# A change to a kernel

A Trainium2 kernel in raw Bass. Each change is traced through the code before it is run; then its result is given, and at the end why.

## The inputs

From the reference program:

~~~python
D_MODEL = 1024
BATCH = 1
SEQ = 256
DEPTH = 1
GRID_W = 64
CTX_LEN = 256
EPS = 1e-6
DN_HEADS = 4
DN_DK = 128
DN_DV = 128
DN_KEY = DN_HEADS * DN_DK
DN_VAL = DN_HEADS * DN_DV
DN_CONV = 3
CHUNK = 64
SC_WIDTH = 512
SC_CONV = 3
FN_GROUPS = 4
FN_GROUP_DIM = 128
FN_WIDTH = FN_GROUPS * FN_GROUP_DIM
N_BRANCH = 3
D_FF = ((8 * D_MODEL // 3 + 255) // 256) * 256
IN_SIZES = (2 * DN_KEY + DN_VAL, DN_VAL, 4 * DN_HEADS, 3 * SC_WIDTH, FN_WIDTH)
N_IN = 2 * DN_KEY + DN_VAL + DN_VAL + 4 * DN_HEADS + 3 * SC_WIDTH + FN_WIDTH
DEPTH_2 = 2
HEAD_DIM = 64
ROPE_BASE = 10000.0
CHUNK_2 = 128
D_RET = D_MODEL // 2
D_MLSTM = D_MODEL // 2
H_RET = D_RET // HEAD_DIM
H_MLSTM = D_MLSTM // HEAD_DIM
CONV_W = 3
AB_IN = 4 * D_RET + 4 * D_MLSTM + 4 * H_MLSTM
AB_SPLITS = tuple(int(s) for s in np.cumsum([D_RET] * 4 + [D_MLSTM] * 4))
H_ATTN = D_MODEL // HEAD_DIM
H_KV = 4
GQA_G = H_ATTN // H_KV
WINDOW = 128
BLK = 128
ATTN_IN = D_MODEL + 2 * H_KV * HEAD_DIM
def setup_inputs(seed=0):
    out = dict(first_inputs(seed))
    for name, value in second_inputs(seed + 1).items():
        if name != "x":
            out[name + "_2"] = value
    return out
def setup_inputs(seed=0):
    import zlib
    import numpy as np
    out = dict(_drawn_inputs(seed))
    spreads = {}
    factors = {'ctx': 12.032,
     'c_ctx': 20.693,
     'norm1_g': 6.198,
     'dn_a_log': 2.978,
     'dn_onorm_g': 35.307,
     'b_gate': 8.0,
     'norm2_g': 8.0,
     'final_g': 2.683,
     'norm_w_2': 5.555,
     'ret_norm_w_2': 8.0,
     'mlstm_conv_b_2': 64.0,
     'mlstm_norm_w_2': 46.26,
     'attn_q_norm_w_2': 21.458,
     'attn_k_norm_w_2': 8.0,
     'attn_sink_2': 8.0}
    for name, (base, spread) in spreads.items():
        noise = np.random.default_rng([zlib.crc32(name.encode()), seed]).standard_normal(out[name].shape)
        drawn = base * np.exp(spread * noise) if base else spread * noise
        out[name] = jnp.asarray(drawn.astype(out[name].dtype))
    for name, factor in factors.items():
        out[name] = (out[name] * factor).astype(out[name].dtype)
    return out
~~~

## The kernel

This version passes the check below. Parts that the changes do not touch are left out, as marked.

~~~python
import numpy as np
import concourse.bass as bass
import concourse.mybir as mybir
F32 = mybir.dt.float32
F32R = mybir.dt.float32r
ALU = mybir.AluOpType
ACT = mybir.ActivationFunctionType
AX = mybir.AxisListType
P = 128
D = 1024
KD = D // P
L = 256
T = 2 * L
# ... lines 14 to 18 left out
BANKS = 8
# ... lines 20 to 24 left out
MODS_FIRST = 9
EPS = 1e-6
# ... lines 27 to 51 left out
ALL_POOL = ("z", "scc", "sx", "sb", "fn", "mg", "mv", "mo")
def make_plan():
    tile, chunks, entries, entry_of, fences = {}, [], [], {}, []
    def add(*key):
        tile[key] = len(tile)
# ... lines 57 to 62 left out
    def entry(words, keys):
# ... lines 64 to 68 left out
        by = 1 if keys[0][0] in ALL_POOL else len(entries) % 2
        nth = sum(e["by"] == by for e in entries) + 1
        entries.append({"chunk": len(chunks) - 1, "off": off, "words": words, "by": by, "nth": nth})
    def split(name, i, keys, words=KD * P):
# ... lines 73 to 94 left out
    mods = [0]
    def mod(count=1):
        for _ in range(count):
            n = mods[0]
            if n < MODS:
                chunk("mod", n)
                direct([("modrow", n)])
            if 0 < n <= MODS:
                add("modcol", n - 1)
# ... lines 104 to 109 stand in the diff
                norm(early)
# ... lines 111 to 126 stand in the diff
    split("w_ba", 0, [("ba", 0)])
    for j in range(6, 16):
# ... lines 129 to 196 left out
        split("w_o", j, [("wo", 2 * j), ("wo", 2 * j + 1)])
    norm("a2")
# ... lines 199 to 205 stand in the diff
        split("w_ab", j, [(what, i), (what, i + 1)])
    for i in range(4):
# ... lines 208 to 266 left out
        split("w_abo", j, [("abo", 2 * j), ("abo", 2 * j + 1)])
    norm("b2")
# ... lines 269 to 275 stand in the diff
        add("akss", i)
    for i in range(2):
# ... lines 278 to 309 left out
def build(nc, dram, out):
# ... lines 311 to 313 left out
    words = [0]
    def sb(name, shape, at=None, dt=F32):
        n = int(np.prod(shape[1:]))
        start = words[0] if at is None else at
        assert start + n <= limit, (name, start + n, limit)
        if at is None:
            words[0] += n
        return nc.alloc_sbuf_tensor_at(name, list(shape), dt, offset=base + 4 * start)
# ... lines 322 to 326 left out
    phase_at = words[0]
    c1 = sb("const_1", [P, NC1])
    words[0] = phase_at + max(NC1, NC2)
    modrow_at = words[0]
    modrow = sb("modrow", [P, 2, 256])
    mods = sb("mods", [P, 3, 48, 2])
    coef = sb("coef", [P, 6, KD, 2])
    tiny_at = words[0]
# ... lines 335 to 341 stand in the diff
    h_hi = sb("h_hi", [P, KD, T], dt=F32R)
    h_lo = sb("h_lo", [P, KD, T], dt=F32R)
    arena = words[0]
# ... lines 345 to 347 left out
    def CA(name):
        a, b = CALL[name]
        return call[:, a:b]
    def K1(name):
        a, b = C1[name]
        return c1[:, a:b]
    ident = CA("ident")
    sqh = sb("sqh", [P, KD, T], h_at)
    sqh2 = sb("sqh2", [P, KD, T], arena)
    hraw = sb("hraw", [P, 4, T], arena + 16384)
# ... lines 358 to 362 left out
    a2 = arena + 12288
# ... lines 364 to 398 left out
    c2 = sb("const_2", [P, NC2], phase_at)
# ... lines 400 to 411 left out
    qd = sb("qd", [P, 2, 4, P], arena + 5120)
# ... lines 413 to 419 stand in the diff
    cb2 = sb("cb2", [P, 3, 520], arena + 18432)
# ... lines 421 to 453 left out
    ps = nc.alloc_psum_tensor("ps", [P, BANKS, 512], F32)
    psum_full = nc.alloc_semaphore("psum_full")
    bank_free = [nc.alloc_semaphore(f"bank_free{i}") for i in range(BANKS)]
# ... lines 457 to 463 left out
    def sem(name):
        if name not in named:
            named[name] = nc.alloc_semaphore(name)
        return named[name]
    def full(eng, *key):
        eng.wait_ge(psum_full, tile[key] + 1)
    def evacuated(eng, *key):
        eng.wait_ge(bank_free[tile[key] % BANKS], tile[key] // BANKS + 1)
    def bank(*key):
        return ps[:, tile[key] % BANKS, :]
    def free(ins, *key):
        ins.then_inc(bank_free[tile[key] % BANKS], 1)
    def chunk_landed(eng, n):
        eng.wait_ge(landed[n % RAW], 16 * (n // RAW + 1))
    def entry_split(eng, e):
        eng.wait_ge(lo_ready[entries[e]["by"]], entries[e]["nth"])
# ... lines 480 to 493 left out
        def link(ins):
            own[who] += 1
            ins.then_inc(s, 1)
            eng.wait_ge(s, own[who])
# ... lines 498 to 502 left out
    def softplus_act(act, link, name, r, midway=None):
        act.wait_ge(sem(name + "_x"), 1)
        link(nc.scalar.activation(r[:, 1, :], r[:, 0, :], ACT.Abs))
        nc.scalar.activation(r[:, 1, :], r[:, 1, :], ACT.Exp, scale=-1.0).then_inc(sem(name + "_e"), 1)
# ... lines 507 to 510 left out
    def softplus_dve(dve, link, name, r, tmp):
        V = nc.vector
# ... lines 513 to 517 left out
        link(V.reciprocal(tmp, tmp))
# ... lines 519 to 522 left out
    def scan_dve(dve, src, dst, op, start, done):
        V = nc.vector
        for d in range(2):
            rr = slice(32 * d, 32 * d + 32)
            turn = 1 if d == 0 else -1
            for c in range(NC):
                tk = slice(CH * c, CH * c + CH)
                ins = V.tensor_tensor_scan(dst[rr, tk][:, ::turn], CA("ones")[rr, :], src[rr, tk][:, ::turn], start,
                                           ALU.mult, op)
# ... lines 532 to 537 stand in the diff
    def _(sp):
        sp.dma_start(small[:, 0:NSMALL], dram["small"]).then_inc(sem("small_in"), 16)
        sp.dma_start(call[:], dram["const_all"]).then_inc(sem("small_in"), 16)
        sp.dma_start(res_c[:], dram["ctx"]).then_inc(sem("x_in"), 16)
        sp.dma_start(res_l[:], dram["x"]).then_inc(sem("x_in"), 16)
        for n, ch in enumerate(chunks):
            if n >= RAW:
                old = chunks[n - RAW]
                if old["last"] is not None:
                    sp.wait_ge(psum_full, old["last"] + 1)
                for e in old["entries"]:
                    entry_split(sp, e)
            src = dram[ch["name"]][ch["i"]]
            sp.dma_start(raw[n % RAW][:, 0:src.shape[1]], src).then_inc(landed[n % RAW], 16)
            if n == MODS_FIRST + 4:
                sp.dma_start(c1[:], dram["const_1"]).then_inc(sem("c1_in"), 16)
            if (ch["name"], ch["i"]) == ("ffn_in0", 0):
                full(sp, "ydn", KD - 1)
                sp.dma_start(res_c[:], dram["ctx_2"]).then_inc(sem("ctx2_in"), 16)
                sp.dma_start(c2[:], dram["const_2"]).then_inc(sem("ctx2_in"), 16)
            if (ch["name"], ch["i"]) == ("w_at", 0):
                full(sp, "fo1", 3 * KD - 1)
                sp.dma_start(window[:], dram["window"]).then_inc(sem("window_in"), 16)
        evacuated(sp, "fo2", 3 * KD - 1)
        sp.dma_start(out, res_l[:]).then_inc(sem("stored"), 16)
        sp.wait_ge(sem("stored"), 16)
    @block.gpsimd
    def _(pool):
        link = linker(pool, "pool", pool_own)
# ... lines 567 to 569 left out
                nc.gpsimd.tensor_tensor(wl[e % SPLIT][:, 0:entries[e]["words"]], part(e),
                                        wh[e % SPLIT][:, 0:entries[e]["words"]].bitcast(F32),
                                        ALU.subtract).then_inc(lo_ready[1], 1)
# ... lines 573 to 608 left out
    def _(pe):
# ... lines 610 to 612 left out
        def begin(*key):
            t = tile[key]
            assert t == nexts[0], (key, t, nexts[0])
            nexts[0] += 1
            if t >= BANKS:
                pe.wait_ge(bank_free[t % BANKS], t // BANKS)
            return ps[:, t % BANKS, :]
        def close(ins):
            ins.then_inc(psum_full, 1)
# ... lines 622 to 629 left out
        def dense(key, xh, xl, nk, cols, before=None):
# ... lines 631 to 663 left out
        def hdense(key, cols, first=None):
# ... lines 665 to 667 left out
        modn = [0]
        def mod_one():
# ... lines 670 to 673 left out
            if n < MODS:
                w = slot("mod", n)
                b = begin("modrow", n)
                for k in range(KD):
                    j = k % 4
                    o = SMALL["cvec"][0] + 16 * min(n // 24, 1) + 2 * k
                    ins = nc.tensor.matmul(b[32 * j:32 * j + 32, 0:256], small[:, o:o + 32],
                                           w[:, 256 * k:256 * k + 256], start=(k < 4), stop=(k >= 4),
                                           skip_group_check=True)
# ... lines 683 to 688 left out
                                           start=True, stop=True)
                close(ins)
# ... lines 691 to 715 stand in the diff
                entry_split(pe, e)
            bs = [begin(*key) for key in keys]
# ... lines 718 to 729 left out
        def ffn(nm, norm_name, halves, early=None, after=None):
            cols = slice(T - L * halves, T)
# ... lines 732 to 755 stand in the diff
            hdense(("qkv", m), ALL)
            if m % 2:
# ... lines 758 to 760 left out
        for what in ("z", "scc", "sx", "sb", "fn"):
            for i in range(4):
                hdense((what, i), LAT)
                if i % 2:
                    if what != "z":
                        pe.wait_ge(sem("l2_sq"), m + 1)
                        close(nc.tensor.matmul(begin("l2", m), CA("ones"), sqr[:, m % 2, :], start=True, stop=True))
# ... lines 768 to 800 left out
        for br, (gate, y, src) in enumerate((("g1", "ysc", scy), ("g2", "yfn", fy))):
# ... lines 802 to 885 left out
                    ins = nc.tensor.matmul(b[near, 64 * i:64 * i + 64], B["A"][far, d, i, near],
                                           B["TT"][far, d, i, far], start=True, stop=True)
# ... lines 888 to 942 left out
        for i in range(2):
            pe.wait_ge(sem("o_sq"), i + 1)
            b = begin("oss", i)
            close(nc.tensor.matmul(b, CA("mean_128"), vbf(i), start=True, stop=True))
# ... lines 947 to 955 left out
        mod(2)
# ... lines 957 to 965 stand in the diff
        for what, src, x in (("rswq", "rq", lq), ("rswk", "rk", lk)):
            for i in range(4):
                evacuated(pe, src, i)
                b = begin(what, i)
                close(nc.tensor.matmul(b[:, 0:L], K2("swap"), x[:, i, L:T], start=True, stop=True))
        def turn(what, src):
            for c in range(NC):
                b = begin(what, c)
                for i in range(4):
                    ins = nc.tensor.transpose(b[:, P * i:P * i + P], src[:, i, CH * c:CH * c + CH], ident)
# ... lines 976 to 1048 left out
        for s in range(NC):
            cc = chunk_of(s)
# ... lines 1051 to 1087 left out
            if s < 3:
                for d, c in enumerate(cc):
# ... lines 1090 to 1096 left out
        for i in range(4):
            mod((2, 0, 1, 0)[i])
            pe.wait_ge(sem("msq"), i + 1)
            close(nc.tensor.matmul(begin("mss", i), CA("mean_64"), msq[:, i % 2, :], start=True, stop=True))
        mod()
# ... lines 1102 to 1110 stand in the diff
            pe.wait_ge(sem("k_sq"), i + 1)
            close(nc.tensor.matmul(begin("akss", i), CA("mean_64"), asq[:, i, :], start=True, stop=True))
# ... lines 1113 to 1115 left out
        def query_sums(i):
            pe.wait_ge(sem("q_sq"), i + 1)
            b = begin("aqss", i)
            for qt in range(2):
                ins = nc.tensor.matmul(b[:, 2 * qt:2 * qt + 2], asq[:, i % 2, P * qt:P * qt + P],
                                       CA("mean_64")[:, 0:P:64], start=True, stop=True)
# ... lines 1122 to 1131 left out
        for u in range(-1, 16 + 2):
# ... lines 1133 to 1143 left out
            if 1 <= u <= 16:
                pe.wait_ge(sem("p_ready"), u)
                for hf in range(2):
                    b = begin("pt", u - 1, hf)
                    for c in range(NC):
                        ins = nc.tensor.transpose(b[:, P * c:P * c + P], sc3[:, (u - 1) % 3, hf, P * c:P * c + P],
                                                  ident)
# ... lines 1151 to 1161 left out
                close(ins)
        for m in range(KD):
# ... lines 1164 to 1170 stand in the diff
        link = linker(act, "act", act_own)
        A = nc.scalar.activation
        eps = S("eps")
        modn = [0]
        def hi(e):
# ... lines 1176 to 1180 left out
            A(wh[e % SPLIT][:, 0:x["words"]], part(e), ACT.Copy).then_inc(hi_ready, 1)
        ahead = splitter(hi)
        def mod(count=1):
            for _ in range(count):
                n = modn[0]
                modn[0] += 1
                if n < MODS:
                    full(act, "modrow", n)
                    free(A(modrow[:, n % 2, :], bank("modrow", n)[:, 0:256], ACT.Copy), "modrow", n)
        def square(name, k, nm_res, dst=sqh):
# ... lines 1191 to 1203 stand in the diff
                    evacuated(act, *of(k))
                    square(name, k, nm_res, dst)
        def shift(name, nidx, nm_res):
            lay, sec = nidx // 2, 3 * (nidx % 2)
            for k in range(KD):
                act.wait_ge(sem(name + "_mul"), k + 1)
                for r, cc in nm_res:
                    v = 0 if r is res_l else 1
                    ins = A(h_hi[:, k, cc], hraw[:, k % 4, cc], ACT.Identity,
                            bias=mods[:, lay, 8 * sec + k, v:v + 1])
                ins.then_inc(sem(name + "_hi"), 1)
        def decay(d, n):
            if d + n == 0:
                act.wait_ge(sem("ctx2_in"), 32)
            if n < 8:
                A((Wd if d == 0 else Wb)[:, 4 * (n % 2) + n // 2, :], K2("dist_f" if d == 0 else "dist_b"), ACT.Exp,
                  scale=S("lgb")[:, 8 * d + n:8 * d + n + 1])
            else:
                A(QD[:, d, n - 8, :], K2("pos_f" if d == 0 else "pos_b"), ACT.Exp,
                  scale=S("lgp")[:, 2 * (n - 8) + d:2 * (n - 8) + d + 1])
        CT, LT = (res_c, slice(0, L)), (res_l, slice(L, T))
        def final_squares(k):
            A(sqh[:, k, L:T], res_l[:, k, :], ACT.Square)
            A(sqh[:, k, 0:L], res_l[:, k, :], ACT.Square, scale=S("fing")[:, k:k + 1]).then_inc(sem("b1_sq"), 1)
        def ffn(nm, halves, early=None, after=None):
            c0 = T - L * halves
            for g, (k0, nk) in enumerate(GROUPS):
# ... lines 1231 to 1238 stand in the diff
                        if j >= 4:
                            act.wait_ge(sem("g_split" + nm), j - 3)
                        free(A(sil[:, j % 4, c0:T], bank("fa" + nm, j)[:, c0:T], ACT.Silu), "fa" + nm, j)
                        ahead("fb" + nm, j)
                        mod(sprinkled(nm, j))
                    if j > k0:
                        i = j - 1
                        evacuated(act, "fb" + nm, i)
                        A(gh[:, i - k0, c0:T], sil[:, i % 4, c0:T], ACT.Copy).then_inc(sem("g_hi" + nm), 1)
                for m in range(KD):
                    ahead("fo" + nm, KD * g + m, depth=min(SPLIT, KD * (3 - g) + 2 - m))
                    if nm == "0" and g < 2 and m < 6:
                        decay(g, 2 * m)
                        decay(g, 2 * m + 1)
                    if g == 2 and after == "c1":
                        behind(after, m, lambda k: ("fo" + nm, 2 * KD + k), (CT, LT))
                    if g == 2 and after == "b1":
                        for k in ((m - 2,) if m < KD - 1 else (m - 2, m - 1, m)):
                            if k >= 0:
                                evacuated(act, "fo0", 2 * KD + k)
                                final_squares(k)
# ... lines 1260 to 1266 stand in the diff
        shift("a1", 0, (CT, LT))
        act.wait_ge(sem("cb_zero"), 1)
        for m in range(13):
            if m < 12:
# ... lines 1271 to 1274 left out
                A(cb[:, m % 3, 1:1 + L], bank("qkv", m)[:, 0:L], ACT.Copy)
                free(A(cb[:, m % 3, L + 2:L + 2 + 4 * (GRID + 1)].rearrange("p (r w) -> p r w", r=4)[:, :, 0:GRID],
                       bank("qkv", m)[:, L:T].rearrange("p (r w) -> p r w", r=4), ACT.Copy), "qkv", m)
# ... lines 1278 to 1289 left out
        A(rows[0:64, 0, :], bank("ba", 0)[0:64, :], ACT.Identity, bias=S("dtb")[0:64, :]).then_inc(sem("dsp_x"), 1)
# ... lines 1291 to 1354 left out
        for s in range(NC):
            cs = chunk_of(s)
            lat = s >= 2
            for d in range(2):
# ... lines 1359 to 1370 left out
                A(B["E"][:, d], B["E"][:, d], ACT.Exp, scale=-1.0).then_inc(sem("D"), 1)
            mod(2)
            if lat:
                for d in range(2):
                    n = 2 * s + d
                    act.wait_ge(sem("E2"), n - 3)
                    A(B["E"][:, d], B["E"][:, d], ACT.Exp, scale=-1.0).then_inc(sem("DT"), 1)
# ... lines 1378 to 1408 left out
        for i in range(2):
            full(act, "oss", i)
            free(A(B["kd"][:, i].rearrange("p a b -> p (a b)"), bank("oss", i), ACT.Sqrt, bias=eps), "oss", i)
# ... lines 1412 to 1416 left out
        for k in range(KD):
            evacuated(act, "ydn", k)
            A(mgh[:, k, :], merged[:, k, :], ACT.Copy).then_inc(sem("mg_hi"), 1)
        mod(2)
# ... lines 1421 to 1436 stand in the diff
                ahead(what, i)
                full(act, what, i)
                free(A(dst[:, i, :], bank(what, i), ACT.Copy, scale=sc), what, i)
        A(tin2[:, 32:40], S("lgp"), ACT.Exp, scale=float(CH))
        act.wait_ge(sem("kdec_log"), 1)
        A(tin2[:, 0:16], tin2[:, 16:32], ACT.Exp).then_inc(sem("decays"), 1)
        def values(what):
            for half in range(2):
                for c in range(NC):
                    ahead(what, half, c)
                    full(act, what, half, c)
                    free(A(vext[:, c, 2 * half:2 * half + 2, :, 0:64],
                           bank(what, half, c)[:, 0:256].rearrange("p (t i e) -> p t i e", i=2, e=64), ACT.Copy),
# ... lines 1450 to 1478 left out
        def conv_silu(m):
            dst = lq[:, m, :] if m < 4 else lk[:, m - 4, :]
            act.wait_ge(sem("mconv_sum"), m + 1)
            A(dst.rearrange("p (r w) -> p r w", r=2),
              cy2[:, m % 2, 0:2 * (L + 1)].rearrange("p (r w) -> p r w", r=2)[:, :, 0:L], ACT.Silu,
              bias=S("mcb")[:, m:m + 1]).then_inc(sem("mconv_done"), 1)
# ... lines 1485 to 1504 left out
        A(scr[0:64, 0, :], scr[0:64, 1, :], ACT.Identity, bias=S("gatef")[0:64, :]).then_inc(sem("mlf_x"), 1)
# ... lines 1506 to 1517 left out
        for s in range(NC):
            cc = chunk_of(s)
# ... lines 1520 to 1542 left out
        for k in range(KD):
            if k >= 4:
                act.wait_ge(sem("mout_ready"), k - 3)
            A(rmh[:, k, :], (rout if k < 4 else mout)[:, k % 4, :], ACT.Copy).then_inc(sem("rm_hi"), 1)
# ... lines 1547 to 1557 stand in the diff
            ahead("ak", i)
            full(act, "ak", i)
            A(asq[:, i, :], bank("ak", i), ACT.Square).then_inc(sem("k_sq"), 1)
            free(A(ak[:, i, :], bank("ak", i), ACT.Copy, scale=S("knw")), "ak", i)
        for c in range(NC):
            ahead("av", 0, c)
            full(act, "av", 0, c)
            free(A(va[:, c], bank("av", 0, c)[:, 0:256].rearrange("p (t e) -> p t e", t=2), ACT.Copy), "av", 0, c)
        ahead("aq", 0)
        for i in range(2):
            full(act, "akss", i)
            free(A(ars[:, i, :], bank("akss", i), ACT.Sqrt, bias=eps), "akss", i)
        def query_root(i):
            full(act, "aqss", i)
            free(A(rq[:, i, :], bank("aqss", i)[:, 0:4], ACT.Sqrt, bias=S("eps64"), scale=64.0), "aqss", i)
# ... lines 1573 to 1583 left out
        for u in range(16 + 2):
            if u == 1:
                mod(3)
            if u < 16:
                act.wait_ge(sem("s_ready"), u + 1)
                t4 = tin4[:, u % 3, :]
                for hf in range(2):
                    A(sc3[:, u % 3, hf, :], sc3[:, u % 3, hf, :], ACT.Exp, bias=t4[:, 2 + hf:3 + hf],
                      accum_out=t4[:, 4 + hf:5 + hf])
                    ins = A(t4[:, 6 + hf:7 + hf], S("sink")[:, 2 * (u // 2) + hf:2 * (u // 2) + hf + 1], ACT.Exp,
                            bias=t4[:, 2 + hf:3 + hf])
                ins.then_inc(sem("e_ready"), 1)
            if 1 <= u <= 16:
                w_ = u - 1
                for hf in range(2):
                    full(act, "pt", w_, hf)
                    free(A(PTa[:, w_ % 2, hf], bank("pt", w_, hf).rearrange("p (c q) -> p c q", c=NC), ACT.Copy),
                         "pt", w_, hf)
            if u >= 2:
                full(act, "ao", u - 2)
                A(aoh[:, (u - 2) // 2, P * (u % 2):P * (u % 2) + P], bank("ao", u - 2)[:, 0:P],
                  ACT.Copy).then_inc(sem("ao_hi"), 1)
# ... lines 1606 to 1612 stand in the diff
    @block.vector
    def _(dve):
        link = linker(dve, "dve", dve_own)
        V = nc.vector
        modn = [0]
        def lo(e):
            if entries[e]["by"] == 0:
                dve.wait_ge(hi_ready, e + 1)
                V.tensor_tensor(wl[e % SPLIT][:, 0:entries[e]["words"]], part(e),
                                wh[e % SPLIT][:, 0:entries[e]["words"]].bitcast(F32),
                                ALU.subtract).then_inc(lo_ready[0], 1)
        ahead = splitter(lo)
        def mod(count=1):
            for _ in range(count):
                n = modn[0]
                modn[0] += 1
                if 0 < n <= MODS:
                    n -= 1
                    full(dve, "modcol", n)
                    lay, c = n // 24, n % 24
                    o = 48 * lay + 2 * c
                    bias = S("bmod")[:, o:o + 2].unsqueeze(2).to_broadcast([P, 2, 2])
                    free(V.tensor_tensor(mods[:, lay, 2 * c:2 * c + 2, :],
                                         bank("modcol", n)[:, 0:4].rearrange("p (m v) -> p m v", m=2), bias,
                                         ALU.add), "modcol", n)
                    if c in (7, 19):
                        evacuated(dve, "modcol", n)
                        i = 2 * lay + (c == 19)
                        sec = 1 if c == 7 else 4
# ... lines 1642 to 1652 stand in the diff
                        dve.wait_ge(sem(name + "_h"), k - 3)
# ... lines 1654 to 1662 stand in the diff
                    for r, cc in halves:
                        v = 0 if r is res_l else 1
                        ins = V.scalar_tensor_tensor(h_lo[:, i, cc], hraw[:, i % 4, cc],
                                                     mods[:, lay, 8 * sec + i, v:v + 1],
                                                     h_hi[:, i, cc].bitcast(F32), ALU.add, ALU.subtract)
                    ins.then_inc(sem(name + "_h"), 1)
        CT, LT = (res_c, slice(0, L)), (res_l, slice(L, T))
        def ffn(nm, lay, halves, early=None):
            c0 = T - L * len(halves)
# ... lines 1672 to 1678 stand in the diff
                    if j < k0 + nk:
                        ahead("fa" + nm, j)
                        ahead("fb" + nm, j)
                        evacuated(dve, "fa" + nm, j)
                        full(dve, "fb" + nm, j)
                        free(V.tensor_tensor(sil[:, j % 4, c0:T], bank("fb" + nm, j)[:, c0:T], sil[:, j % 4, c0:T],
                                             ALU.mult), "fb" + nm, j)
                        mod(sprinkled(nm, j))
                    if j > k0:
                        i = j - 1
                        dve.wait_ge(sem("g_hi" + nm), i + 1)
                        V.tensor_tensor(gl[:, i - k0, c0:T], sil[:, i % 4, c0:T],
                                        gh[:, i - k0, c0:T].bitcast(F32), ALU.subtract).then_inc(sem("g_split" + nm), 1)
                for m in range(KD):
                    ahead("fo" + nm, KD * g + m, depth=min(SPLIT, KD * (3 - g) + 2 - m))
                    full(dve, "fo" + nm, KD * g + m)
                    if g:
                        evacuated(dve, "fo" + nm, KD * (g - 1) + m)
                    for i, (r, cc) in enumerate(halves):
                        v = 0 if r is res_l else 1
                        ins = V.scalar_tensor_tensor(r[:, m, :], bank("fo" + nm, KD * g + m)[:, cc],
                                                     mods[:, lay, 40 + m, v:v + 1], r[:, m, :], ALU.mult, ALU.add)
# ... lines 1701 to 1707 stand in the diff
        norm("a1", 0, (CT, LT))
        def conv(dst, src, w, n):
            link(V.tensor_scalar(dst[:, 0:n], src[:, 0:n], w[:, 0:1], None, ALU.mult))
            link(V.scalar_tensor_tensor(dst[:, 0:n], src[:, 1:n + 1], w[:, 1:2], dst[:, 0:n], ALU.mult, ALU.add))
            return V.scalar_tensor_tensor(dst[:, 0:n], src[:, 2:n + 2], w[:, 2:3], dst[:, 0:n], ALU.mult, ALU.add)
# ... lines 1713 to 1762 left out
            free(V.tensor_tensor(scy[:, i, :], bank("sb", i)[:, 0:L], scy[:, i, :], ALU.mult), "sb", i)
# ... lines 1764 to 1792 left out
        for s in range(NC):
# ... lines 1794 to 1814 left out
                    ins = V.scalar_tensor_tensor(B["A"][:, d, i], bank("KK", n)[:, P * i:P * i + P], be,
                                                 B["E"][:, d, i], ALU.mult, ALU.mult)
# ... lines 1817 to 1820 left out
                    ins = V.tensor_tensor(Xc[h, d, 0], B["A"][h, d, :, h], mask, ALU.mult)
                ins.then_inc(sem("x0_ready"), 1)
                for h in HALF:
                    ins = V.tensor_copy(Ac[h, d], B["A"][h, d, :, h])
# ... lines 1825 to 1889 left out
            if lat:
                for d in range(2):
# ... lines 1892 to 1894 left out
                    src = bank("O", n).rearrange("p (h e) -> p h e", h=4)
# ... lines 1896 to 1930 left out
        for m in range(KD):
            ahead("wo", m, depth=min(SPLIT, KD + 2 - m))
# ... lines 1933 to 1939 stand in the diff
                                  S("poscol")[:, d:d + 1], None, ALU.mult)
        ins.then_inc(sem("kdec_log"), 1)
# ... lines 1942 to 1954 stand in the diff
            return V.tensor_tensor(x, x, tmp, ALU.add)
        mod(3)
        for k in range(KD):
            ahead(("rq", "rk")[k // 4], k % 4)
            V.scalar_tensor_tensor(res_l[:, k, :], res_l[:, k, :], S("fing")[:, k:k + 1], rfin[:],
# ... lines 1960 to 1982 left out
        for s in range(NC):
            cc = chunk_of(s)
# ... lines 1985 to 2005 left out
            for what, d in jobs:
# ... lines 2007 to 2009 left out
                src = bank(what, s).rearrange("p (t e) -> p t e", t=4)
# ... lines 2011 to 2078 left out
        for s in range(NC):
            cc = chunk_of(s)
# ... lines 2081 to 2110 left out
            for d, c in enumerate(cc):
# ... lines 2112 to 2117 left out
                src = bank("MN", n).rearrange("p (t e) -> p t e", t=4)
# ... lines 2119 to 2144 left out
        def project(what, lay, halves):
            for m in range(KD):
                ahead(what, m, depth=min(SPLIT, KD + 2 - m))
                full(dve, what, m)
                for r, cc in halves:
                    v = 0 if r is res_l else 1
                    src = bank(what, m)[:, cc] if len(halves) == 2 else bank(what, m)[:, 0:L]
                    ins = V.scalar_tensor_tensor(r[:, m, :], src, mods[:, lay, 16 + m, v:v + 1], r[:, m, :],
                                                 ALU.mult, ALU.add)
# ... lines 2154 to 2163 stand in the diff
            t = artmp[:, z % 2, :]
            full(dve, *sw)
# ... lines 2166 to 2171 left out
        for z in range(2):
            link(rotate(ak[:, z, L:T], ("aksw", z), z))
            evacuated(dve, "akss", z)
            link(V.reciprocal(ars[:, z, :], ars[:, z, :]))
# ... lines 2176 to 2186 left out
        for u in range(16 + 3):
            if u < 16:
# ... lines 2189 to 2191 left out
                for hf in range(2):
                    full(dve, "as", u, hf)
                    by = rq[:, u // 2, 2 * (u % 2) + hf:2 * (u % 2) + hf + 1]
# ... lines 2195 to 2204 left out
            if 1 <= u <= 16:
# ... lines 2206 to 2209 left out
                link(V.reciprocal(t4[:, 4:6], t4[:, 4:6]))
                V.tensor_tensor(sc3[:, w_ % 3], sc3[:, w_ % 3], t4[:, 4:6].unsqueeze(2).to_broadcast([P, 2, T]),
                                ALU.mult).then_inc(sem("p_ready"), 1)
            if u >= 3:
                w_ = u - 3
                dve.wait_ge(sem("ao_hi"), w_ + 1)
                o = slice(P * (w_ % 2), P * (w_ % 2) + P)
# ... lines 2217 to 2223 stand in the diff
def _feat(a):
    return a.reshape(-1, P).T
def _chunks(w, cols=512):
    k, n = w.shape
    return np.ascontiguousarray(w.reshape(k // P, P, n // cols, cols).transpose(2, 1, 0, 3)).reshape(
        n // cols, P, k // P * cols)
# ... lines 2230 to 2235 left out
def _constants():
# ... lines 2237 to 2251 left out
    c1 = np.zeros((P, NC1))
# ... lines 2253 to 2267 left out
    c2 = np.zeros((P, NC2))
# ... lines 2269 to 2299 left out
def layout(a):
# ... lines 2301 to 2344 left out
    ca, c1, c2, window = _constants()
# ... lines 2346 to 2379 left out
    for nm, w1, w2 in (("0", a["w_ffn_in"][0], a["w_ffn_out"][0]), ("1", a["ffn_w_in_2"][0], a["ffn_w_out_2"][0]),
                       ("2", a["ffn_w_in_2"][1], a["ffn_w_out_2"][1])):
        arrays["ffn_in" + nm] = ffn_in(w1)
        for g, (k0, nk) in enumerate(GROUPS):
            arrays["ffn_out%s_%d" % (nm, g)] = _tiles(w2[P * k0:P * (k0 + nk)])
    return arrays
def kernel(**inputs):
# ... lines 2387 to 2390 left out
    for name, a in layout({k: np.asarray(v) for k, v in inputs.items()}).items():
        a = np.ascontiguousarray(a)
        arrays["in_" + name] = a
        dram[name] = nc.dram_tensor("in_" + name, a.shape, mybir.dt.from_np(a.dtype), kind="ExternalInput").ap()
# ... lines 2395 to 2399 left out
~~~

## The check

Each version is built for the chip and then run in the instruction-level simulator with its race detector on. The run must end, and the outputs must be finite and agree with the reference within bounds. A version can fail by a data race, a semaphore race, a deadlock, NaN or inf, wrong values, a read of memory that it has not written, or a refusal by the build. The simulator fills memory that was never written with NaN and refuses most reads of bytes that still belong to an earlier tile. The race detector takes semaphore waits and drains, with what follows from them, as order. Queue order serves between TensorE's matmuls and transposes, except in the row-tile case below; on another engine it does not order a compute instruction's write after an earlier compute instruction's read, whatever the distance. It also counts as data races, when nothing orders them, two engines on one PSUM bank and 32-partition quadrant, reads included; two matmuls from different row tiles of one tiling mode into one bank and quadrant; and two Pool instructions in which different Q7 cores both read or both write the same 16 partitions, the cores being counted from each operand's start partition. A wait on an engine's compute instruction covers its earlier compute instructions. Most reads of SBUF or PSUM bytes last written under another tensor's name are refused, padding included.

## Change 1, to the kernel above

~~~diff
--- before.py
+++ after.py
@@ -104,6 +104,8 @@
             mods[0] += 1
     def norm(name):
         add("ss", name)
+    def spread(name):
+        add("sp", name)
     def ffn(name, early=None):
         for g, (k0, nk) in enumerate(GROUPS):
             if g == 2 and early:
@@ -111,16 +113,22 @@
             for j in range(k0, k0 + nk):
                 if j == 0:
                     load("ffn_in" + name, 0, [("fa" + name, 0), ("fb" + name, 0)])
-                    mod(2 if name == "0" else 3)
+                    mod()
+                    spread({"0": "a2", "1": "b2", "2": "c2"}[name])
+                    mod(1 if name == "0" else 2)
                     use([("fa" + name, 0), ("fb" + name, 0)])
                 else:
                     split("ffn_in" + name, j, [("fa" + name, j), ("fb" + name, j)])
+                if g == 2 and early and j == k0:
+                    spread(early)
                 mod(sprinkled(name, j))
             for mp in range(KD // 2):
                 split("ffn_out%s_%d" % (name, g), mp, [("fo" + name, KD * g + 2 * mp + i) for i in range(2)], nk * P)
     norm("a1")
     for _ in range(MODS_FIRST):
         mod()
+        if mods[0] == MODS_FIRST - 1:
+            spread("a1")
     for j in range(6):
         split("w_in", j, [("qkv", 2 * j), ("qkv", 2 * j + 1)])
         mod()
@@ -199,7 +207,9 @@
     ffn("0", "b1c")
     norm("b1")
     load("w_ab", 0, [("rq", 0), ("rq", 1)])
-    mod(3)
+    mod()
+    spread("b1")
+    mod(2)
     use([("rq", 0), ("rq", 1)])
     for j in range(1, 4):
         what, i = ("rq", "rk")[j // 2], 2 * (j % 2)
@@ -269,7 +279,9 @@
     ffn("1")
     norm("c1")
     load("w_at", 4, [("ak", 0), ("ak", 1)])
-    mod(3)
+    mod()
+    spread("c1")
+    mod(2)
     use([("ak", 0), ("ak", 1)])
     by_token("w_atv", 0, [("av", 0, c) for c in range(NC)])
     for i in range(2):
@@ -335,7 +347,10 @@
     tiny = sb("tiny", [P, 320])
     spare = words[0]
     words[0] += 512
-    rstd = sb("rstd", [P, T])
+    rstdc = sb("rstdc", [P, L])
+    rc = sb("rc", [P, P])
+    rdone = sb("rdone", [P, 8])
+    words[0] += T - L - P - 8
     res_c = sb("res_c", [P, KD, L])
     res_l = sb("res_l", [P, KD, L])
     h_at = words[0]
@@ -413,7 +428,7 @@
     kd2 = sb("kd2", [P, 2, 4, P], work)
     tin2 = tiny
     rfin = sb("rfin", [P, L], arena + 21504)
-    tfin = sb("tfin", [P, L], arena + 21760)
+    tfin = sb("tfin", [P, 64], arena + 21760)
     cfin = tiny[:, 48:56]
     Sr = sb("Sr", [P, 2, 4, 64], spare)
     rtmp = sb("rtmp", [P, 4, L], arena + 16384)
@@ -532,6 +547,17 @@
         ins.then_inc(sem(done), 1)
         dve.wait_ge(sem(done), 1)
     HALF = (slice(0, 64), slice(64, P))
+    def groups_of(name):
+        return {"a2": (2, 3), "b1c": (0, 1), "c2": (2, 3)}.get(name, (0, 1, 2, 3))
+    def group_rows(name):
+        gs = groups_of(name)
+        return slice(32 * gs[0], 32 * gs[-1] + 32)
+    def group_tokens(name, x, g):
+        if name == "b1":
+            return x.rearrange("p (h t) -> p h t", h=2)[:, :, 64 * g:64 * g + 64]
+        return x[:, P * g:P * g + P]
+    def group_cols(name, x):
+        return x.rearrange("p (h t) -> p h t", h=2) if name == "b1" else x
     block_cm = nc.Block()
     block = block_cm.__enter__()
     @block.sync
@@ -691,25 +717,35 @@
         def mod(count=1):
             for _ in range(count):
                 mod_one()
-        def square_sum(name, k, cols, src=sqh):
+        def square_sum(name, k, src=sqh):
             t = tile["ss", name]
             if k == 0:
                 pe.wait_ge(bank_free[t % BANKS], t // BANKS)
             pe.wait_ge(sem(name + "_sq"), k + 1)
-            ins = nc.tensor.matmul(ps[:, t % BANKS, cols], CA("mean_d"), src[:, k, cols], start=(k == 0),
-                                   stop=(k == KD - 1))
+            for g in groups_of(name):
+                ins = nc.tensor.matmul(group_cols(name, ps[32 * g:32 * g + 32, t % BANKS, 0:P]),
+                                       CA("mean_d")[:, 0:32], group_tokens(name, src[:, k, :], g), start=(k == 0),
+                                       stop=(k == KD - 1), skip_group_check=True)
             if k == KD - 1:
                 begin("ss", name)
                 close(ins)
-        def norm(name, cols):
+        def norm(name):
             for k in range(KD):
-                square_sum(name, k, cols)
-        def behind(name, m, cols, src=sqh):
+                square_sum(name, k)
+        def spread(name):
+            pe.wait_ge(sem(name + "_rc"), 1)
+            b = begin("sp", name)
+            rn = group_rows(name)
+            for g in groups_of(name):
+                ins = nc.tensor.matmul(group_tokens(name, b, g), ident[rn, 32 * g:32 * g + 1].to_broadcast([rn.stop - rn.start, P]),
+                                       group_cols(name, rc[rn, :]), start=True, stop=True)
+            close(ins)
+        def behind(name, m, src=sqh):
             if m >= 2:
-                square_sum(name, m - 2, cols, src)
+                square_sum(name, m - 2, src)
             if m == KD - 1:
-                square_sum(name, m - 1, cols, src)
-                square_sum(name, m, cols, src)
+                square_sum(name, m - 1, src)
+                square_sum(name, m, src)
         def dense_pair(keys, xh, xl, out_cols, name):
             es = [entry_of[key] for key in keys]
             for e in es:
@@ -732,24 +768,30 @@
             xh, xl = lambda k: h_hi[:, k, cols], lambda k: h_lo[:, k, cols]
             for g, (k0, nk) in enumerate(GROUPS):
                 if g == 2 and early:
-                    norm(early, slice(0, L))
+                    norm(early)
                 for j in range(k0, k0 + nk):
                     if j == 0:
-                        mod(2 if nm == "0" else 3)
+                        mod()
+                        spread(norm_name)
+                        mod(1 if nm == "0" else 2)
                         dense_pair([("fa" + nm, 0), ("fb" + nm, 0)], xh, xl, cols, norm_name)
                     else:
                         for what in ("fa", "fb"):
                             dense((what + nm, j), xh, xl, KD, cols)
+                    if g == 2 and early and j == k0:
+                        spread(early)
                     mod(sprinkled(nm, j))
                 for m in range(KD):
                     dense(("fo" + nm, KD * g + m), lambda k: gh[:, k, cols], lambda k: gl[:, k, cols], nk, cols,
                           (lambda k: pe.wait_ge(sem("g_split" + nm), k0 + k + 1)) if m == 0 else None)
                     if g == 2 and after:
-                        behind(after, m, slice(0, T))
+                        behind(after, m)
         pe.wait_ge(sem("small_in"), 32)
-        norm("a1", slice(0, T))
+        norm("a1")
         for _ in range(MODS_FIRST):
             mod()
+            if modn[0] == MODS_FIRST - 1:
+                spread("a1")
         hdense_pair([("qkv", 0), ("qkv", 1)], "a1")
         mod()
         for m in range(2, 12):
@@ -957,9 +999,11 @@
         for m in range(KD):
             dense(("wo", m), lambda k: mgh[:, k, :], lambda k: mgl[:, k, :], KD, slice(0, L),
                   (lambda k: pe.wait_ge(sem("mg_split"), k + 1)) if m == 0 else None)
-            behind("a2", m, slice(L, T))
+            behind("a2", m)
         ffn("0", "a2", 1, "b1c", "b1")
-        mod(3)
+        mod()
+        spread("b1")
+        mod(2)
         hdense_pair([("rq", 0), ("rq", 1)], "b1")
         for what, i in (("rq", 2), ("rq", 3), ("rk", 0), ("rk", 1), ("rk", 2), ("rk", 3)):
             hdense((what, i), ALL)
@@ -1102,9 +1146,11 @@
         for m in range(KD):
             dense(("abo", m), lambda k: rmh[:, k, :], lambda k: rml[:, k, :], KD, ALL,
                   (lambda k: pe.wait_ge(sem("rm_split"), k + 1)) if m == 0 else None)
-            behind("b2", m, slice(0, T))
+            behind("b2", m)
         ffn("1", "b2", 2, None, "c1")
-        mod(3)
+        mod()
+        spread("c1")
+        mod(2)
         hdense_pair([("ak", 0), ("ak", 1)], "c1")
         by_token("av", 0)
         for i in range(2):
@@ -1164,7 +1210,7 @@
             if m == 0:
                 evacuated(pe, "ao", 15)
             dense(("ato", m), lambda k: aoh[:, k, :], lambda k: aol[:, k, :], KD, slice(0, L))
-            behind("c2", m, slice(L, T), sqh2)
+            behind("c2", m, sqh2)
         ffn("2", "c2", 1)
     @block.scalar
     def _(act):
@@ -1191,13 +1237,14 @@
             for r, cc in nm_res:
                 ins = A(dst[:, k, cc], r[:, k, :], ACT.Square)
             ins.then_inc(sem(name + "_sq"), 1)
-        def root(name, cols):
+        def root(name):
+            rows_n = group_rows(name)
             full(act, "ss", name)
-            free(A(rstd[:, cols], bank("ss", name)[:, cols], ACT.Sqrt, bias=eps), "ss", name)
-        def norm(name, cols, nm_res):
+            free(A(rc[rows_n, :], bank("ss", name)[rows_n, 0:P], ACT.Sqrt, bias=eps[rows_n, :]), "ss", name)
+        def norm(name, nm_res):
             for k in range(KD):
                 square(name, k, nm_res)
-            root(name, cols)
+            root(name)
         def behind(name, m, of, nm_res, dst=sqh):
             for k in ((m - 2,) if m < KD - 1 else (m - 2, m - 1, m)):
                 if k >= 0:
@@ -1231,8 +1278,11 @@
                 if g == 2:
                     if early:
                         act.wait_ge(sem("ctx2_in"), 32)
-                        norm(early, CT[1], (CT,))
+                        norm(early, (CT,))
                 for j in range(k0, k0 + nk + 1):
+                    if g == 2 and early and j == k0 + 1:
+                        full(act, "sp", early)
+                        free(A(rstdc[:], bank("sp", early)[:, 0:L], ACT.Copy), "sp", early)
                     if j < k0 + nk:
                         ahead("fa" + nm, j)
                         full(act, "fa" + nm, j)
@@ -1260,7 +1310,7 @@
         act.wait_ge(sem("small_in"), 32)
         A(S("cvec"), S("cvec"), ACT.Silu).then_inc(sem("cst_ready"), 1)
         act.wait_ge(sem("x_in"), 32)
-        norm("a1", slice(0, T), (CT, LT))
+        norm("a1", (CT, LT))
         for _ in range(MODS_FIRST):
             mod()
         ahead("qkv", 0, depth=2)
@@ -1421,16 +1471,19 @@
         for m in range(KD):
             ahead("wo", m, depth=min(SPLIT, KD + 2 - m))
             behind("a2", m, lambda k: ("wo", k), (LT,))
-        root("a2", slice(L, T))
+        root("a2")
         mod(2)
         shift("a2", 1, (LT,))
         ffn("0", 1, "b1c", "b1")
         full(act, "ss", "b1")
-        A(tfin[:], bank("ss", "b1")[:, L:T], ACT.Identity, scale=EPS).then_inc(sem("fin_eps"), 1)
+        A(tfin[:], bank("ss", "b1")[:, 64:P], ACT.Identity, scale=EPS).then_inc(sem("fin_eps"), 1)
+        A(rc[:, 64:P], bank("ss", "b1")[:, 64:P], ACT.Sqrt, bias=eps)
         act.wait_ge(sem("fin_both"), 1)
-        A(rstd[:, L:T], tfin[:], ACT.Sqrt).then_inc(sem("fin_root"), 1)
-        free(A(rfin[:], bank("ss", "b1")[:, L:T], ACT.Sqrt, bias=eps), "ss", "b1")
-        mod(3)
+        free(A(rc[:, 0:64], tfin[:], ACT.Sqrt), "ss", "b1")
+        mod()
+        full(act, "sp", "b1")
+        A(rfin[:], bank("sp", "b1")[:, L:T], ACT.Copy).then_inc(sem("fin_copied"), 1)
+        mod(2)
         shift("b1", 2, (CT, LT))
         for what, dst, sc in (("rq", lq, 1.0), ("rk", lk, 0.125)):
             for i in range(4):
@@ -1547,11 +1600,11 @@
         for m in range(KD):
             ahead("abo", m, depth=min(SPLIT, KD + 2 - m))
             behind("b2", m, lambda k: ("abo", k), (CT, LT))
-        root("b2", slice(0, T))
+        root("b2")
         mod(3)
         shift("b2", 3, (CT, LT))
         ffn("1", 2, None, "c1")
-        root("c1", slice(0, T))
+        root("c1")
         mod(3)
         shift("c1", 4, (CT, LT))
         for i in range(2):
@@ -1606,7 +1659,7 @@
         for m in range(KD):
             ahead("ato", m, depth=min(SPLIT, KD + 2 - m))
             behind("c2", m, lambda k: ("ato", k), (LT,), sqh2)
-        root("c2", slice(L, T))
+        root("c2")
         mod(3)
         shift("c2", 5, (LT,))
         ffn("2", 1)
@@ -1642,11 +1695,13 @@
                         g = S("gain")[:, 8 * i:8 * i + 8].unsqueeze(2).to_broadcast([P, KD, 2])
                         link(V.scalar_tensor_tensor(coef[:, i], mods[:, lay, 8 * sec:8 * sec + 8, :], 1.0, g,
                                                     ALU.add, ALU.mult))
-        def inverse(name, cols):
+        def inverse(name):
+            rows_n = group_rows(name)
             evacuated(dve, "ss", name)
-            link(V.reciprocal(rstd[:, cols], rstd[:, cols]))
+            V.reciprocal(rc[rows_n, :], rc[rows_n, :]).then_inc(sem(name + "_rc"), 1)
         def norm(name, idx, halves):
             lay, sec = idx // 2, 3 * (idx % 2)
+            full(dve, "sp", name)
             for k in range(KD + 1):
                 if k < KD:
                     if k >= 4:
@@ -1654,9 +1709,16 @@
                     for r, cc in halves:
                         v = 0 if r is res_l else 1
                         by = cfin[:, k:k + 1] if (name, v) == ("b1", 0) else coef[:, idx, k, v:v + 1]
-                        ins = V.scalar_tensor_tensor(hraw[:, k % 4, cc], r[:, k, :], by, rstd[:, cc],
+                        root_inv = bank("sp", name)[:, cc]
+                        if name == "b1":
+                            root_inv = bank("sp", name)[:, 0:L] if v == 0 else rstdc[:]
+                        ins = V.scalar_tensor_tensor(hraw[:, k % 4, cc], r[:, k, :], by, root_inv,
                                                      ALU.mult, ALU.mult)
                     ins.then_inc(sem(name + "_mul"), 1)
+                    if k == KD - 1:
+                        if name == "b1":
+                            dve.wait_ge(sem("fin_copied"), 1)
+                        free(V.memset(rdone[:], 0.0), "sp", name)
                 if k > 0:
                     i = k - 1
                     dve.wait_ge(sem(name + "_hi"), i + 1)
@@ -1672,7 +1734,7 @@
             for g, (k0, nk) in enumerate(GROUPS):
                 if g == 2:
                     if early:
-                        inverse(early, slice(0, L))
+                        inverse(early)
                 for j in range(k0, k0 + nk + 1):
                     if j == 0:
                         mod(2 if nm == "0" else 3)
@@ -1701,7 +1763,7 @@
                     free(ins, "fo" + nm, KD * g + m)
         dve.wait_ge(sem("small_in"), 32)
         dve.wait_ge(sem("x_in"), 32)
-        inverse("a1", slice(0, T))
+        inverse("a1")
         for _ in range(MODS_FIRST):
             mod()
         ahead("qkv", 0, depth=2)
@@ -1933,7 +1995,7 @@
             full(dve, "wo", m)
             free(V.scalar_tensor_tensor(res_l[:, m, :], bank("wo", m)[:, 0:L], mods[:, 0, 16 + m, 0:1],
                                         res_l[:, m, :], ALU.mult, ALU.add), "wo", m)
-        inverse("a2", slice(L, T))
+        inverse("a2")
         norm("a2", 1, (LT,))
         for d in range(2):
             ins = V.tensor_scalar(tin2[:, 16 + 8 * d:24 + 8 * d], S("lgb")[:, 8 * d:8 * d + 8],
@@ -1942,13 +2004,11 @@
         ffn("0", 0, (LT,), "b1c")
         link(V.tensor_tensor(cfin, coef[:, 2, :, 0], S("fing"), ALU.mult))
         dve.wait_ge(sem("fin_eps"), 1)
-        V.scalar_tensor_tensor(tfin[:], tfin[:], EPS * EPS, bank("ss", "b1")[:, 0:L],
+        V.scalar_tensor_tensor(tfin[:], tfin[:], EPS * EPS, bank("ss", "b1")[:, 0:64],
                                ALU.add, ALU.add).then_inc(sem("fin_both"), 1)
-        dve.wait_ge(sem("fin_root"), 1)
-        link(V.reciprocal(rstd[:, L:T], rstd[:, L:T]))
+        inverse("b1")
+        evacuated(dve, "sp", "b1c")
         norm("b1", 2, (CT, LT))
-        evacuated(dve, "ss", "b1")
-        link(V.reciprocal(rfin[:], rfin[:]))
         def rope(x, swapped, tmp):
             V.tensor_tensor(tmp, swapped, K2("rope_s"), ALU.mult)
             link(V.tensor_tensor(x, x, K2("rope_c"), ALU.mult))
@@ -2154,10 +2214,10 @@
                 free(ins, what, m)
         dve.wait_ge(sem("x2_ready"), 8)
         project("abo", 1, (CT, LT))
-        inverse("b2", slice(0, T))
+        inverse("b2")
         norm("b2", 3, (CT, LT))
         ffn("1", 1, (CT, LT))
-        inverse("c1", slice(0, T))
+        inverse("c1")
         norm("c1", 4, (CT, LT))
         mod(3)
         def rotate(x, sw, z):
@@ -2217,7 +2277,7 @@
                 free(V.tensor_tensor(aol[:, w_ // 2, o], bank("ao", w_)[:, 0:P], aoh[:, w_ // 2, o].bitcast(F32),
                                      ALU.subtract), "ao", w_)
         project("ato", 2, (LT,))
-        inverse("c2", slice(L, T))
+        inverse("c2")
         norm("c2", 5, (LT,))
         ffn("2", 2, (LT,))
     block_cm.__exit__(None, None, None)
~~~

### Trace

1. The hunks in order.
- Plan: a new tile `("sp", name)` per norm, placed after one `mod()`; for `b1c` after the first split of group 2; for `a1` after 8 mods.
- SBUF: `rstd` [P,512] becomes `rstdc` [P,256], `rc` [P,128], `rdone` [P,8] plus 120 words of padding; `tfin` shrinks to [P,64].
- Helpers `groups_of`, `group_rows`, `group_tokens`, `group_cols`.
- PE: `square_sum` writes 32-partition column tiles of bank `ss`; `spread` broadcasts `rc` rows into bank `sp` after `name_rc`.
- ACT: `root` writes `rc`; copies of `sp b1c` to `rstdc` and `sp b1` to `rfin`; the `b1` block is reordered; `fin_root` goes, `fin_copied` comes.
- DVE: `inverse` increments `name_rc`; `norm` reads bank `sp`, and frees it on a `memset` of `rdone`; the `rfin` reciprocal is removed.

2. Space: 256+128+8+120 = 512 words, equal to the old `rstd`. No offsets move.

3. Does tile order in the plan match PE's `begin` order? Plan: `ss a1`, eight mods, `sp a1`, one mod; PE the same through `modn[0] == MODS_FIRST - 1`. In `ffn`, `j == 0` gives mod, spread, mod(1 or 2) on both sides, with names a2, b2, c2. For `g == 2, j == k0` both put `spread(early)` after fa/fb and before `mod(sprinkled)`. `b1` and `c1` give mod, spread, mod(2) on both. The assert in `begin` holds.

4. Matmul operands. `square_sum`: output `ps[32g:32g+32, bank, 0:128]`, stationary `mean_d[:, 0:32]`, K=128. Each group starts its accumulation in its own quadrant; the Trainium skill, PSUM — Partial Sum Buffer, states that groups in different quadrants of one bank are independent. For `a2`, g=2,3 read `sqh[:, k, 256:512]`, the latent half ACT squares. For `b1c`, g=0,1 read 0:256. For `b1`, g reads columns 64g..64g+64 of both halves; output columns 0:64 hold the gain-scaled sums, 64:128 the plain ones. `spread` for `a2`: both operands start at partition 64 with K=64 for both g, so one row tile writes the bank. `ident[rn, 32g]` picks row 32g of `rc`. Whether the builder takes a step-0 stationary operand is not printed and the Trainium skill does not say.

5. Values for `b1`. `rc[:, 64:P]` = sqrt(ms + eps), inverted, spread to `sp[:, L:T]`, copied to `rfin`: the same reciprocal as before. `rc[:, 0:64]` = sqrt(tfin) spreads to `sp[:, 0:L]`, used for the latent half (`v == 0`); the context half uses `rstdc`. `rstdc` is written by ACT before `free(..., "sp", early)` and DVE has `evacuated(dve, "sp", "b1c")`. The arithmetic matches.

6. Deadlock at `a1`? PE `spread` waits `a1_rc`. DVE `inverse("a1")` precedes its mods and waits only on ACT `root`, which precedes ACT's mods. `sp a1` at tile t is held until DVE's memset. Following tiles: modrow 8, modcol 7, qkv 0.., with mods between; tile t+8 needs the bank back. DVE's ninth mod needs modcol 7 (t+2), then `norm` runs; the memset comes at k=7, after waits on `a1_hi` up to 6, from ACT `shift`, which follows ACT's mods needing modrow 8 (t+1). No cycle.

7. Deadlock elsewhere? For `a2`, DVE runs `inverse` then `norm` with no mod between; PE does mod, spread. ACT does `root`, `mod(2)` needing modrow tiles at t-1 and t+1, then `shift`. Those banks were freed by tiles eight back, earlier in each stream. For `b1c`, DVE `inverse(early)` precedes the j loop, PE spreads after fa/fb k0, and ACT copies at j = k0+1 after Silu of k0. For `b1`, ACT `mod()`, `full(sp b1)`, the `rfin` copy, `mod(2)`, `shift`; the `fin_copied` wait at k=7 is met. All close.

8. Bank `ss b1` readers. ACT reads columns 64:P for `tfin` and increments `fin_eps`. DVE waits `fin_eps` ≥ 1, then `V.scalar_tensor_tensor(tfin[:], tfin[:], EPS * EPS, bank("ss", "b1")[:, 0:64], ...)` on all 128 partitions. ACT's next instruction is `A(rc[:, 64:P], bank("ss", "b1")[:, 64:P], ACT.Sqrt, bias=eps)`, placed before `act.wait_ge(sem("fin_both"), 1)`. Is that ACT read ordered with the DVE read? DVE's wait covers only the `tfin` instruction and earlier ones; the `rc` Sqrt is later. ACT has not yet waited on `fin_both`. In the old code ACT's second bank read, the `rfin` Sqrt, came after the `fin_both` wait. Now two engines read the same bank and all four quadrants unordered; disjoint columns do not help, as the PSUM page states that ScalarE-read against VectorE-read on one bank and quadrant collides. This is a data race by the check's rule.

9. Bank `sp b1` readers. ACT: `full(act, "sp", "b1")`, then `A(rfin[:], bank("sp", "b1")[:, L:T], ACT.Copy)`. DVE: `full(dve, "sp", name)`, then at k=0 the latent multiply reads `bank("sp", name)[:, 0:L]`. DVE waits on `fin_copied` only at `k == KD - 1`, after its eight reads. Both engines are released by the same `psum_full` value, and nothing orders DVE's k=0 read against ACT's copy. A second bank conflict, later than step 8.

10. Reuse of `rc`. ACT `root(next)` overwrites rows PE read in the previous `spread`. ACT's `full(act, "ss", next)` waits on a later PE instruction, which covers the earlier spread; DVE's reciprocal precedes that spread through `name_rc`. For `b1`, `full(act, "ss", "b1")` covers `spread("b1c")`. DVE `inverse("b1")` waits on the `ss b1` free, attached to ACT's last Sqrt, covering both `rc` writes. Ordered.

11. The `rdone` memset. It frees bank `sp` after earlier DVE reads, and a wait on it covers them. Successive memsets of `rdone` are separated by later `full(dve, "sp", ...)` waits on PE matmuls that follow `inverse` on DVE, which follows the previous memset; the write-after-write is ordered. `rdone` is never read.

12. The `rfin` read on DVE after `norm("b1")` follows the `fin_copied` wait at k=7. Closed. The removed `evacuated(dve, "ss", "b1")` reappears inside `inverse`.

13. Weighing. Tile order, deadlock and values close on printed lines. The only earlier risk is a build refusal of the broadcast stationary operand or the partition-64 row tile, which no printed line shows. The unordered ACT and DVE reads of bank `ss b1` (step 8) are present on every schedule, and those of `sp b1` (step 9) follow. The forecast is a data race, a PSUM bank conflict at `b1`.

Verdict before the run: it fails with a data race (chance of passing: 7 in 100).

### Result

The version failed with a data race.

~~~text
PsumBankConflict: PSUM bank conflict (core 0): DVE READ(ps) and the earlier Activation READ(ps) both use PSUM bank 5, partitions 0-31, and nothing orders them: the earlier instruction is Activation instruction #560 and engine DVE is only synchronized with Activation instructions through #559.
Prior Instruction I-15890 : ACT Activation out=[dt.float32@rc_66_set+64:[[128, 128], [1, 64]]] in=[dt.float32@ps_set+2624:[[4096, 128], [1, 64]], dt.float32@small_58_set+307:[[400, 128], [1, 1]], 1, 0] func=ActivationFunctionType.Sqrt 
Current Instruction I-18623 : DVE TensorScalarPtr wait:S[fin_eps]>=1 out=[dt.float32@tfin_132_set:[[64, 128], [1, 64]]] in=[dt.float32@tfin_132_set:[[64, 128], [1, 64]], 0.000000000001, dt.float32@ps_set+2560:[[4096, 128], [1, 64]]] op0=AluOpType.add reverse0=False op1=AluOpType.add reverse1=False apply_transpose=False is_tensor_scalar_addr=False is_scalar_tensor_tensor=True is_tensor_tensor_scan=False negate_second_output=False  update:S[fin_both]++1
~~~

## Trying a fix

Step 8 found this: Activation #560 (I-15890, the `rc` Sqrt, `ps` bank 5) lies beyond #559, which `fin_eps` covers for DVE I-18623. The `rc` read must precede the `fin_eps` increment. Step 9's slip on `sp b1` needs `fin_copied` before DVE's first multiply.

~~~diff
--- before.py
+++ after.py
@@ -1477,6 +1477,6 @@
         ffn("0", 1, "b1c", "b1")
         full(act, "ss", "b1")
+        A(rc[:, 64:P], bank("ss", "b1")[:, 64:P], ACT.Sqrt, bias=eps)
         A(tfin[:], bank("ss", "b1")[:, 64:P], ACT.Identity, scale=EPS).then_inc(sem("fin_eps"), 1)
-        A(rc[:, 64:P], bank("ss", "b1")[:, 64:P], ACT.Sqrt, bias=eps)
         act.wait_ge(sem("fin_both"), 1)
         free(A(rc[:, 0:64], tfin[:], ACT.Sqrt), "ss", "b1")
@@ -1703,4 +1703,6 @@
             lay, sec = idx // 2, 3 * (idx % 2)
             full(dve, "sp", name)
+            if name == "b1":
+                dve.wait_ge(sem("fin_copied"), 1)
             for k in range(KD + 1):
                 if k < KD:
@@ -1717,6 +1719,4 @@
                     ins.then_inc(sem(name + "_mul"), 1)
                     if k == KD - 1:
-                        if name == "b1":
-                            dve.wait_ge(sem("fin_copied"), 1)
                         free(V.memset(rdone[:], 0.0), "sp", name)
                 if k > 0:
~~~

With the swap, `fin_eps` covers both ACT reads of bank `ss b1`, and the last Sqrt reads only `tfin`. The early `fin_copied` wait orders ACT's copy before every DVE read of `sp b1`. It adds no cycle: the copy needs only `spread("b1")`, which follows `inverse("b1")`, and DVE already needed `b1_hi`, which comes after the copy. No space or count changes. The remaining risk is a fault after `b1` that the first stop hid. Chance of passing: 85 in 100.

The patched version passed the check.

The run confirms that the patch cures the reported pair; no run tested the `fin_copied` hunk alone, and the patched version was not run on a chip. "must precede" is too strong: a Sqrt behind the `fin_both` wait would serve too. "needs only `spread("b1")`" is false: ScalarE's `mod()` precedes the copy. "before DVE's first multiply" is too strong as well: the first multiply is the context one, which reads `rstdc`, and only the latent one reads bank `sp b1`. Given up is overlap: `fin_copied` also holds back that context multiply.

## Why change 1 failed

The deciding rule is in the check and in the Trainium skill, "PSUM — Partial Sum Buffer": two engines on one bank and quadrant collide, read against read and disjoint columns included. Before the change, ScalarE's second read of `ss b1`, the `rfin` Sqrt, stood behind the `fin_both` wait. The change put the `rc` Sqrt ahead of that wait and behind the instruction that increments `fin_eps`, so neither semaphore orders it against VectorE's read.

A chip would be harmed where the two reads overlap: VectorE's read is released as the `tfin` Identity completes, and the Sqrt stands next in ScalarE's queue with no wait. The page reports an error status and wrong data for colliding readers. This was not run on a chip.

The trace in hindsight. Step 8 decided it and named the exact pair in the message. Step 9's second conflict was not reported, since the run stopped at the first. The patched version closes it too, but no run showed it by itself.

Step 7 is false in "modrow tiles at t-1 and t+1". The plan's `mod` adds `modrow` n and then `modcol` n-1 before `sp`, so the `modrow` tiles sit at t-2 and t+1. The verdict is unaffected.

The doubt of steps 4 and 13 is settled for the build: it accepted the broadcast stationary operand and the partition-64 row tile. Steps 3, 6 and 7 rested partly on left-out lines (`direct`, `load`, `use`, `dense_pair`); the pass of the patched version bears out their conclusions on tile order and deadlock.

To carry over. When a change adds or moves an access to a PSUM bank, check it against every access that another engine makes to the same bank and 32-partition quadrant, reads against reads included. For each such pair, waits must order one access after the other; either order serves, and the two engines may take turns. A wait on a compute instruction's increment covers that instruction and that engine's earlier compute instructions, but not its later ones. Disjoint columns do not separate the accesses.
